# A change to a kernel

A Trainium2 kernel in Tile for eight cores. Each change is traced through the code before it is run; then its result is given, and at the end why.

## The inputs

From the reference program:

~~~python
D_MODEL = 2048
BATCH = 1
SEQ = 512
DEPTH = 1
CTX_LEN = 256
GRID_W = 64
D_MIX = D_MODEL
GLA_HEADS = 4
GLA_DK = 128
GLA_DV = 256
GLA_KW = GLA_HEADS * GLA_DK
GLA_VW = GLA_HEADS * GLA_DV
GATE_RANK = 16
GATE_NORM = 16.0
CHUNK = 64
CONV_W = D_MIX - GLA_VW
CONV_K = 3
FFN_HIDDEN = -(-8 * D_MODEL // (3 * 256)) * 256
IN_COLS = 2 * GLA_KW + 2 * GLA_VW + 2 * GATE_RANK + 3 * CONV_W
EPS = 1e-6
kernel_name = "hymba_style_gla_shortconv_flow_block"
_drawn_inputs = setup_float32
def setup_float32(seed: int = 0) -> dict:
    key = jax.random.key(0)
    ks = jax.random.split(key, 24)
    nrm = lambda k, shape, s: jax.random.normal(k, shape, jnp.float32) * s
    D, L = D_MODEL, DEPTH
    return {
        "x": nrm(ks[0], (BATCH, SEQ, D), 1.0),
        "c": nrm(ks[1], (BATCH, D), 1.0),
        "ctx": nrm(ks[2], (BATCH, CTX_LEN, D), 1.0),
        "c_ctx": nrm(ks[3], (D,), 1.0),
        "w_mod": nrm(ks[4], (L, D, 6 * D), 0.5 * D ** -0.5),
        "b_mod": nrm(ks[5], (L, 6 * D), 0.01),
        "norm1_g": 1.0 + nrm(ks[6], (L, D), 0.05),
        "norm2_g": 1.0 + nrm(ks[7], (L, D), 0.05),
        "w_in": nrm(ks[8], (L, D, IN_COLS), D ** -0.5),
        "w_gate_f": nrm(ks[9], (L, GATE_RANK, GLA_KW), GATE_RANK ** -0.5),
        "b_gate_f": nrm(ks[10], (L, GLA_KW), 0.1),
        "w_gate_b": nrm(ks[11], (L, GATE_RANK, GLA_KW), GATE_RANK ** -0.5),
        "b_gate_b": nrm(ks[12], (L, GLA_KW), 0.1),
        "gla_norm_g": 1.0 + nrm(ks[13], (L, GLA_DV), 0.05),
        "conv_w": nrm(ks[14], (L, CONV_K, CONV_W), CONV_K ** -0.5),
        "w_out": nrm(ks[15], (L, D_MIX, D), D_MIX ** -0.5),
        "w_ffn_gate": nrm(ks[16], (L, D, FFN_HIDDEN), D ** -0.5),
        "w_ffn_up": nrm(ks[17], (L, D, FFN_HIDDEN), D ** -0.5),
        "w_ffn_down": nrm(ks[18], (L, FFN_HIDDEN, D), FFN_HIDDEN ** -0.5),
        "final_g": 1.0 + nrm(ks[19], (D,), 0.05),
    }
def setup_float32(seed=0):
    import zlib
    import numpy as np
    out = dict(_drawn_inputs(seed))
    spreads = {}
    factors = {'ctx': 3.25,
     'c_ctx': 4.959,
     'b_mod': 3.826,
     'norm2_g': 3.762,
     'w_gate_f': 3.641,
     'b_gate_f': 8.0,
     'w_gate_b': 3.18,
     'b_gate_b': 8.0,
     'gla_norm_g': 7.403}
    for name, (base, spread) in spreads.items():
        noise = np.random.default_rng([zlib.crc32(name.encode()), seed]).standard_normal(out[name].shape)
        drawn = base * np.exp(spread * noise) if base else spread * noise
        out[name] = __import__('jax').numpy.asarray(drawn.astype(out[name].dtype))
    for name, factor in factors.items():
        out[name] = (out[name] * factor).astype(out[name].dtype)
    return out
def setup_inputs():
    return {k: jnp.asarray(v).astype(jnp.bfloat16) for k, v in setup_float32(0).items()}
~~~

## The kernel

This version passes the check below. Parts that the changes do not touch are left out, as marked.

~~~python
import concourse.bass as bass
from concourse import mybir
AX = ("core_a", "core_b", "hbm")
G = [list(range(8))]
ACT = mybir.ActivationFunctionType
ALU = mybir.AluOpType
BF = mybir.dt.bfloat16
F32 = mybir.dt.float32
D = 2048
EPS = 1e-6
def input_shard_spec():
    return {
        "norm1_g": (None, AX),
        "norm2_g": (None, AX),
        "w_gate_f": (None, None, ("core_a", "core_b")),
        "b_gate_f": (None, ("core_a", "core_b")),
        "w_gate_b": (None, None, ("core_a", "core_b")),
        "b_gate_b": (None, ("core_a", "core_b")),
        "gla_norm_g": (None, "hbm"),
        "conv_w": (None, None, AX),
        "w_out": (None, None, AX),
        "w_ffn_down": (None, None, AX),
        "final_g": (AX,),
    }
def kernel(tc, ins, outs):
    nc = tc.nc
    V, S, T, GP, SP = nc.vector, nc.scalar, nc.tensor, nc.gpsimd, nc.sync
    KB = 1024
    pid = SP.partition_id()
    pidg = GP.partition_id()
    from contextlib import ExitStack
    with ExitStack() as es:
        ar = es.enter_context(tc.sbuf_pool(name="arena", bufs=1))
        ps = es.enter_context(tc.psum_pool(name="psum", bufs=8))
        region = {"M": [172 * KB, 195 * KB], "E": [195 * KB, 208 * KB - 32], "L": [195 * KB, 208 * KB - 32],
                  "C": [164 * KB, 172 * KB], "A": [122 * KB, 148 * KB]}
        placed = {}
        def at(off, shape, dt, name, bufs=None):
            return ar.tile(shape, dt, name=name, tag=name, offset=off, bufs=bufs)
        def sb(shape, dt, name, bufs=1, r="M"):
            if name not in placed:
                n = 1
                for v_ in shape[1:]:
                    n *= v_
                n *= 4 if dt == F32 else 2
                n = (n + 31) // 32 * 32 * bufs
                placed[name] = region[r][0]
                region[r][0] += n
                assert region[r][0] <= region[r][1], (name, r, region)
            return at(placed[name], shape, dt, name, bufs)
        def pt(shape, dt=F32, name="ps"):
            return ps.tile(shape, dt, name=name, tag="ps")
        x_d = ins["x"].rearrange("o (t p) d -> p (o t) d", p=128)
        ctx_d = ins["ctx"].rearrange("o (t p) d -> p (o t) d", p=128)
        wm_d = ins["w_mod"].rearrange("o (k p) (g c) -> p (o k) g c", p=128, g=6)
        wi_d = ins["w_in"].rearrange("o (k p) c -> p (o k) c", p=128)
        wo_d = ins["w_out"].rearrange("o (k p) c -> p (o k) c", p=128)
        wg_d = ins["w_ffn_gate"].rearrange("o (k p) c -> p (o k) c", p=128)
        wu_d = ins["w_ffn_up"].rearrange("o (k p) c -> p (o k) c", p=128)
        wd_d = ins["w_ffn_down"].rearrange("o (k p) c -> p (o k) c", p=128)
        out_d = outs[0].rearrange("o (t p) d -> p (o t) d", p=128)
        hist = []
        pe_last = [None]
        def pe(i):
            if pe_last[0] is not None:
                dep(i, pe_last[0])
            pe_last[0] = i
            return i
        def mm_(*a, **k):
            return pe(T.matmul(*a, **k))
        def tr_(*a, **k):
            return pe(T.transpose(*a, **k))
        def dep(after, before, sync=False):
            c = mybir.DependencyClass.Sync if sync else mybir.DependencyClass.NoSync
            r = mybir.DependencyReason.DATA if sync else mybir.DependencyReason.SCHED_ONLY
            tc.add_manual_dep(after.ins, before.ins.name, mybir.DependencyInfo(c, r), reason="order by hand")
        win = [6]
        def ld(out, in_, after=None):
            i = SP.dma_start(out=out, in_=in_)
            if len(hist) >= win[0]:
                dep(i, hist[-win[0]], True)
            if after is not None:
                dep(i, after, True)
            hist.append(i)
            return i
        S.preload_act_table_set("natural_log_exp_and_others")
        wA = at(24 * KB, [128, 16, 2, 256], BF, "wA")
        xr = at(40 * KB, [96, D], BF, "xr")
        def load_wA(k0, k1):
            for k in range(k0, k1, 4):
                for g in range(2):
                    SP.dma_start(out=wA[:, k : k + 4, g, :], in_=wm_d[:, k : k + 4, g, bass.ds(pid * 256, 256)])
        SP.dma_start(out=xr[0:64, :], in_=ins["x"].rearrange("o t d -> (o t) d")[bass.ds(pid * 64, 64), :])
        SP.dma_start(out=xr[64:96, :], in_=ins["ctx"].rearrange("o t d -> (o t) d")[bass.ds(pid * 32, 32), :])
        load_wA(0, 8)
        crow = sb([32, 128], BF, "crow")
        SP.dma_start(out=crow[0:16, :], in_=ins["c"].rearrange("o (k q) -> (o k) q", q=128))
        SP.dma_start(out=crow[16:32, :], in_=ins["c_ctx"].rearrange("(k q) -> k q", q=128))
        vrow = sb([22, 128], BF, "vrow")
        SP.dma_start(out=vrow[0:12, :], in_=ins["b_mod"].rearrange("o (g c) -> (o g) c", g=6)[:, bass.ds(pid * 256, 256)])
        load_wA(8, 16)
        w_in = {}
        wlr = at(72 * KB, [128, 16, 32], BF, "wlr")
        hcol = (pid // 2) * 128
        def load_in(name, off, col, after=None):
            w_in[name] = at(off, [128, 16, 128], BF, "w_" + name)
            for k in range(0, 16, 4):
                ld(w_in[name][:, k : k + 4, :], wi_d[:, k : k + 4, bass.ds(col, 128)], after=after)
        ident = sb([128, 128], BF, "ident")
        identf = sb([128, 128], F32, "identf")
        GP.memset(identf[:], 0.0)
        GP.affine_select(out=identf[:], in_=identf[:], compare_op=ALU.not_equal, fill=1.0, base=0,
                         pattern=[[-1, 128]], channel_multiplier=1)
        GP.tensor_copy(ident[:], identf[:])
        epsc = sb([128, 1], F32, "epsc")
        GP.memset(epsc[:], EPS)
        def rsqrt(o, i, tmp, scale=1.0):
            S.activation(tmp, i, ACT.Ln, scale=scale, bias=epsc[0 : i.shape[0], :])
            S.activation(o, tmp, ACT.Exp, scale=-0.5)
        GP.dma_start(out=vrow[12:14, :], in_=ins["norm1_g"].rearrange("o (i q) -> (o i) q", q=128))
        GP.dma_start(out=vrow[14:16, :], in_=ins["norm2_g"].rearrange("o (i q) -> (o i) q", q=128))
        GP.dma_start(out=vrow[16:17, :], in_=ins["b_gate_f"][:, :])
        GP.dma_start(out=vrow[17:18, :], in_=ins["b_gate_b"][:, :])
        GP.dma_start(out=vrow[18:19, :], in_=ins["gla_norm_g"][:, :])
        GP.dma_start(out=vrow[19:22, :], in_=ins["conv_w"].rearrange("o j c -> (o j) c"))
        wgt = sb([32, 2, 128], BF, "wgt")
        V.memset(wgt[:], 0.0)
        GP.dma_start(out=wgt[0:16, 0, :], in_=ins["w_gate_f"].rearrange("o r c -> (o r) c"))
        GP.dma_start(out=wgt[16:32, 1, :], in_=ins["w_gate_b"].rearrange("o r c -> (o r) c"))
# ... lines 130 to 132 left out
        GP.affine_select(out=maskf[:], in_=maskf[:], compare_op=ALU.is_ge, fill=0.0, base=0,
                         pattern=[[1, 128]], channel_multiplier=-1)
        GP.memset(maskf[0:64, 64:128], 0.0)
        GP.memset(maskb[:], 1.0)
        GP.affine_select(out=maskb[:], in_=maskb[:], compare_op=ALU.is_ge, fill=0.0, base=0,
                         pattern=[[-1, 128]], channel_multiplier=1)
# ... lines 139 to 148 left out
        GP.affine_select(out=sel4[:], in_=sel4[:], compare_op=ALU.is_ge, fill=0.0, base=0,
                         pattern=[[-2, 4]], channel_multiplier=1)
        GP.affine_select(out=sel4[:], in_=sel4[:], compare_op=ALU.is_ge, fill=0.0, base=1,
                         pattern=[[2, 4]], channel_multiplier=-1)
        bsel = sb([4, 4, 128], BF, "bsel", r="E")
        GP.memset(bsel[:], 1.0)
        GP.affine_select(out=bsel[:], in_=bsel[:], compare_op=ALU.is_equal, fill=0.0, base=0,
                         pattern=[[-1, 4], [0, 128]], channel_multiplier=1)
# ... lines 157 to 164 left out
        hm = at(104 * KB, [128, 16, 64], BF, "hm")
        hmc = at(106 * KB, [128, 16, 32], BF, "hmc")
# ... lines 167 to 198 left out
        for k in range(16):
            for g in range(2):
                for i in range(2):
                    mm_(pm[g][i][:], lhsT=wA[:, k, g, i * 128 : i * 128 + 128], rhs=csT[:, :, k],
                             start=k == 0, stop=k == 15)
        ab = sb([128, 2, 2, 2], F32, "ab")
        for i in range(2):
            V.tensor_scalar(ab[:, i, 0, :], pm[1][i][:], bsc1[:, i : i + 1], vec[:, 12 + i : 13 + i], ALU.add, ALU.mult)
            abl = V.tensor_scalar(ab[:, i, 1, :], pm[0][i][:], vec[:, i : i + 1], None, ALU.add)
        aball = sb([128, 8, 2, 2, 2], F32, "aball")
        ld(wlr[:], wi_d[:, :, 3072:3104], after=abl)
        load_in("v", 68 * KB, pid * 128 + 1024, after=abl)
        load_in("k", 73 * KB, hcol + 512)
        load_in("q", 77 * KB, hcol)
        load_in("g", 81 * KB, pid * 128 + 2048)
        win[0] = 4
        load_in("cc", 85 * KB, pid * 128 + 4128)
        load_in("cx", 89 * KB, pid * 128 + 5152)
        load_in("cb", 93 * KB, pid * 128 + 3104)
        xown = sb([128, 4, 256], BF, "xown", r="E")
        ld(xown[:], x_d[:, :, bass.ds(pid * 256, 256)])
        rows = sb([1, 2, 256], BF, "rows")
        ld(rows[:, 0, :], ins["b_mod"][:, bass.ds(pid * 256 + 5 * D, 256)])
        ld(rows[:, 1, :], ins["final_g"].rearrange("(o c) -> o c", o=1))
        wm3 = at(0, [128, 16, 3, 256], BF, "wm3")
        for g in range(3):
            for k in range(0, 16, 4):
                ld(wm3[:, k : k + 4, g, :], wm_d[:, k : k + 4, 2 + g, bass.ds(pid * 256, 256)])
        with tc.collective(replica_groups=G, shared_outs=[hx[:], aball[:]], sems=3) as cc:
            n = [cc.remote_dma_broadcast_einops(hx[:, :, half * 8 : half * 8 + 8, :], hm[:, half * 8 : half * 8 + 8, :],
                                                remote_sem=cc.sems[half], repeat="R p k t -> S p R k t")
                 for half in range(2)]
            na = cc.remote_dma_broadcast_einops(aball[:].rearrange("p r i k w -> p r (i k w)"),
                                                ab[:].rearrange("p i k w -> p (i k w)"),
                                                remote_sem=cc.sems[2], repeat="R p f -> S p R f")
            for half in range(2):
                cc.wait_inc(cc.sems[half], n[half], acquire=[hx[:, :, half * 8 : half * 8 + 8, :]])
            cc.wait_inc(cc.sems[2], na, acquire=[aball[:]])
        def vec_of(kind, w, t):
            return aball[:].rearrange("p r i k w -> p (r i) k w")[:, :, kind, w].unsqueeze(2).to_broadcast([128, 16, t])
        wla = at(108 * KB, [128, 2, 16, 32], BF, "wla")
        b16 = at(110 * KB, [128, 2, 16], BF, "b16")
        for w in range(2):
            GP.tensor_tensor(wla[:, w], wlr[:], vec_of(0, w, 32), ALU.mult)
            GP.tensor_copy(b16[:, w, :], aball[:].rearrange("p r i k w -> p (r i) k w")[:, :, 1, w])
        lown = sb([32, 96], BF, "lown")
        lT = sb([32, 8, 96], BF, "lT", r="A")
        hT = at(44 * KB, [128, 16, 768], BF, "hT")
        def relayout(w, src, c0, n):
            for k in range(16):
                R, i = divmod(k, 2)
                o = hT[:, k, c0 : c0 + n].rearrange("p (r t) -> p r t", r=8)
                a_, b_ = aball[:, R, i, 0, w : w + 1], aball[:, R, i, 1, w : w + 1]
                if k % 3 == 2:
                    S.activation(o, src[:, :, k, :], ACT.Identity, scale=a_, bias=b_)
                else:
                    V.tensor_scalar(o, src[:, :, k, :], a_, b_, ALU.mult, ALU.add)
        pw = pt([128, 512])
        for i in range(14):
            mm_(pw[:], lhsT=ident[:], rhs=hm[:, 0:8, :], start=True, stop=True)
        relayout(0, hx, 0, 512)
        v_sb = sb([128, 6, 128], BF, "v_sb", r="A")
        def proj_v(p, t0, ts):
            for t in ts:
                for k in range(16):
                    mm_(p[:, t, :], lhsT=hT[:, k, (t0 + t) * 128 : (t0 + t) * 128 + 128], rhs=w_in["v"][:, k, :],
                        start=t == 0 and k == 0, stop=k == 15, skip_group_check=True)
        def proj(name, c0, n):
            p = pt([128, n])
            for k in range(16):
                mm_(p[:], lhsT=w_in[name][:, k, :], rhs=hT[:, k, c0 : c0 + n], start=k == 0, stop=k == 15)
            return p
        pvx = pt([128, 4, 128])
        proj_v(pvx, 0, [0, 1, 2, 3])
        S.copy(v_sb[:, 0:4, :], pvx[:])
        pl = pt([32, 98])
        for w, (src, c0, c1) in enumerate(((hm, 0, 64), (hmc, 64, 96))):
            for k in range(16):
                mm_(pl[:, c0:c1], lhsT=wla[:, w, k, :], rhs=src[:, k, :], start=w == 0 and k == 0, stop=k == 15,
                    skip_group_check=True)
        for k in range(16):
            mm_(pl[:, 96:98], lhsT=wlr[:, k, :], rhs=b16[:, :, k], start=False, stop=k == 15, skip_group_check=True)
        nlb = sb([32, 2], F32, "nlb")
        V.tensor_scalar_mul(nlb[:], pl[:, 96:98], -1.0)
        V.tensor_scalar(lown[:, 0:64], pl[:, 0:64], -1.0, nlb[:, 0:1], ALU.mult, ALU.add)
        V.tensor_scalar(lown[:, 64:96], pl[:, 64:96], -1.0, nlb[:, 1:2], ALU.mult, ALU.add)
        with tc.collective(replica_groups=G, shared_outs=[hc[:], lT[:]], sems=2) as cc:
            n1 = cc.remote_dma_broadcast_einops(hc[:], hmc[:], remote_sem=cc.sems[1], repeat="R p k t -> S p R k t")
            n0 = cc.remote_dma_broadcast_einops(lT[:], lown[:], remote_sem=cc.sems[0], repeat="R p f -> S p R f")
            cc.wait_inc(cc.sems[1], n1, acquire=[hc[:]])
            cc.wait_inc(cc.sems[0], n0, acquire=[lT[:]])
        wout = at(148 * KB, [128, 16, 256], BF, "wout")
        for k in range(0, 16, 4):
            ld(wout[:, k : k + 4, :], wo_d[:, k : k + 4, :])
        wgm = at(24 * KB, [128, 16, 640], BF, "wgm")
        wum = at(0, [128, 16, 640], BF, "wum")
        wgx = at(20 * KB, [128, 16, 128], BF, "wgx")
        wux = at(76 * KB, [128, 16, 128], BF, "wux")
        def load_ffn(dst, src, c0, c1, k0=0, k1=16, after=None):
            win[0] = 3 if c0 == 0 else 2
            for k in range(k0, k1, 4):
                ld(dst[:, k : k + 4, c0:c1], src[:, k : k + 4, bass.ds(pid * 640 + c0, c1 - c0)], after=after)
        win[0] = 3
        load_ffn(wgm, wg_d, 0, 256)
        load_ffn(wgm, wg_d, 256, 640, 0, 8)
        def exch(cc, items, order=None):
            k = len(items)
            n = [None] * k
            for i in order or list(range(k)) + [~i for i in range(k)]:
                dst, src, pat = items[i] if i >= 0 else items[~i]
                if i >= 0:
                    n[i] = cc.remote_dma_broadcast_einops(dst, src, remote_sem=cc.sems[i], repeat=pat or "R p f -> S p R f")
                else:
                    cc.wait_inc(cc.sems[~i], n[~i], acquire=[dst])
        fq = []
        def fill_proj(name, evict):
            hold = []
            def step(k):
                if k == 0:
                    hold.append(pt([128, 512]))
                mm_(hold[0][:], lhsT=w_in[name][:, k, :], rhs=hT[:, k, 0:512], start=k == 0, stop=k == 15)
                if k == 15:
                    evict(hold[0])
            fq.extend((lambda k=k: step(k)) for k in range(16))
        def fill(n):
            for _ in range(min(n, len(fq))):
                fq.pop(0)()
        SEG = [(0, 512), (512, 256)]
        gla = [dict() for _ in range(2)]
        for d in range(2):
# ... lines 329 to 331 left out
            gla[d]["dec"] = sb([128, 12], F32, f"dec{d}")
        def softplus():
            last = None
            for d in range(2):
                for seg in (1, 0):
                    c0, n = SEG[seg]
                    p = pt([128, n])
                    mm_(p[:], lhsT=wgt[:, d, :], rhs=lT[:, :, 0:64] if seg == 0 else lT[:, :, 64:96], start=True, stop=True)
                    last = S.activation(gla[d]["nla"][:, c0 : c0 + n], p[:], ACT.Softplus, bias=nbg[:, d : d + 1])
                    V.tensor_tensor_scan(gla[d]["cum"][:, c0 : c0 + n], smask[:, 0:n], gla[d]["nla"][:, c0 : c0 + n], 0.0,
                                         ALU.mult, ALU.add)
            dep(S.preload_act_table_set("natural_log_exp_and_others"), last, True)
        def gates():
            for d in range(2):
                g = gla[d]
                cu = g["cum"][:].rearrange("p (c t) -> p c t", t=64)
                ddc = g["dd"][:].rearrange("p (c t) -> p c t", t=64)
                last = cu[:, :, 63:64]
                S.activation(g["dec"][:], last.rearrange("p c o -> p (c o)"), ACT.Exp, scale=-1.0 / 16)
                base = (100 + 11 * d + (3 if d == 0 else 6)) * KB
                if d == 0:
                    V.tensor_tensor(ddc, cu, last.to_broadcast([128, 12, 64]), ALU.subtract)
                    src = g["cum"]
                else:
                    V.tensor_tensor(g["dd"][:], g["cum"][:], g["nla"][:], ALU.subtract)
                    V.tensor_tensor(g["nla"][:, 0:512].rearrange("p (c t) -> p c t", t=64),
                                    last[:, 0:8, :].to_broadcast([128, 8, 64]), ddc[:, 0:8, :], ALU.subtract)
                    src = g["nla"]
                g["ekd"] = at(base, [128, 768], BF, f"ekd{d}")
                g["ek"] = at(base + 1536, [128, 512], BF, f"ek{d}")
                S.activation(g["ekd"][:], g["dd"][:], ACT.Exp, scale=(1.0 if d == 0 else -1.0) / 16)
                S.activation(g["eq"][:], src[:, 0:512], ACT.Exp, scale=-1.0 / 16)
                S.activation(g["ek"][:], src[:, 0:512], ACT.Exp, scale=1.0 / 16)
        kT = sb([128, 768], BF, "kT", r="A")
        qT = sb([128, 512], BF, "qT", r="A")
        qe = [sb([128, 512], BF, f"qe{d}", r="A") for d in range(2)]
        ke = [sb([128, 512], BF, f"ke{d}", r="A") for d in range(2)]
        kd = [sb([128, 768], BF, f"kd{d}", r="A") for d in range(2)]
        kdt = [sb([128, 6, 128], BF, f"kdt{d}", r="A") for d in range(2)]
        sprev = [sb([128, 8, 128], BF, f"sprev{d}", r="A") for d in range(2)]
        scm = [sb([128, 4, 128], BF, f"scm{d}", r="A") for d in range(2)]
        dsp = [[None] * 12 for _ in range(2)]
        def k_evict(seg, p):
            c0, n = SEG[seg]
            sl = slice(c0, c0 + n)
            S.copy(kT[:, sl], p[:])
            for d in range(2):
                V.tensor_mul(kd[d][:, sl], kT[:, sl], gla[d]["ekd"][:, sl])
                if seg == 0:
                    V.tensor_mul(ke[d][:], kT[:, sl], gla[d]["ek"][:, 0:512])
        def k_states(seg, gap):
            c0, n = SEG[seg]
            nt = n // 128
            t0 = c0 // 128
            dp = [[pt([128, 4, 128]) for _ in range(2)]] * 2 if seg == 1 else [None, None]
            def turn(d):
                pk = pt([128, nt, 128], BF)
                for t in range(nt):
                    tr_(pk[:, t, :], kd[d][:, c0 + t * 128 : c0 + t * 128 + 128], ident[:])
                (V.tensor_copy if seg == 1 and d == 0 else S.copy)(kdt[d][:, t0 : t0 + nt, :], pk[:])
            def outer(d):
                if dp[d] is None:
                    dp[d] = [pt([128, 4, 128]) for _ in range(2)]
                o = 2 * d if seg == 1 else 0
                for t in range(nt):
                    for e in range(2):
                        b = e * 64
                        dsp[d][c0 // 64 + 2 * t + e] = dp[d][e][:, o + t, :]
                        mm_(dp[d][e][:, o + t, :], lhsT=kdt[d][b : b + 64, t0 + t, :],
                            rhs=v_sb[b : b + 64, t0 + t, :], start=True, stop=True)
            turn(0)
            fill(gap)
            turn(1)
            outer(0)
            fill(gap)
            outer(1)
        state = [None, None]
        seqs = ([8, 9, 10, 11] + list(range(8)), [11, 10, 9, 8] + list(range(7, -1, -1)))
        def recur(steps):
            for n in steps:
                for d in range(2):
                    c = seqs[d][n]
                    st = state[d]
                    if n >= 4:
                        S.copy(sprev[d][:, c, :], st[:])
                    if n == 11:
                        continue
                    new = sb([128, 128], F32, f"st{d}", bufs=3, r="A")
                    if st is None:
                        V.tensor_copy(new[:], dsp[d][c])
                    else:
                        V.scalar_tensor_tensor(new[:], st[:], gla[d]["dec"][:, c : c + 1], dsp[d][c], ALU.mult, ALU.add)
                    state[d] = new
        pkx = proj("k", 0, 512)
        relayout(1, hc, 512, 256)
        softplus()
        gates()
        pq = proj("q", 0, 512)
        pvc = pt([128, 2, 128])
        proj_v(pvc, 4, [0, 1])
        S.copy(v_sb[:, 4:6, :], pvc[:])
        pkc = proj("k", 512, 256)
        k_evict(1, pkc)
        k_evict(0, pkx)
        S.mul(qT[:], pq[:], 128 ** -0.5)
        for d in range(2):
            V.tensor_mul(qe[d][:], qT[:], gla[d]["eq"][:])
        pg = proj("g", 0, 512)
        gs = sb([128, 512], BF, "gs", r="C")
        silu = S.activation(gs[:], pg[:], ACT.Silu)
        dep(S.preload_act_table_set("natural_log_exp_and_others"), silu, True)
        ccs = sb([128, 512], F32, "ge", r="C")
        up = sb([128, 8, 66], F32, "up", r="C")
        yv = sb([128, 8, 64], F32, "yv", r="C")
        yc = [sb([128, 256], BF, f"yc{h}", r="E") for h in range(2)]
        GP.memset(up[:], 0.0)
        done = {}
        def ev_cx(p):
            V.tensor_mul(up[:, :, 1:65], p[:].rearrange("p (r w) -> p r w", w=64), ccs[:].rearrange("p (r w) -> p r w", w=64))
            S.mul(yv[:], up[:, :, 1:65], vec[:, 20:21])
            V.scalar_tensor_tensor(yv[:], up[:, :, 0:64], vec[:, 19:20], yv[:], ALU.mult, ALU.add)
            V.scalar_tensor_tensor(yv[:], up[:, :, 2:66], vec[:, 21:22], yv[:], ALU.mult, ALU.add)
        def ev_cb(p):
            for h in range(2):
                done["yc"] = V.tensor_mul(yc[h][:], p[:, h * 256 : h * 256 + 256],
                                          yv[:].rearrange("p r w -> p (r w)")[:, h * 256 : h * 256 + 256])
        fill_proj("cc", lambda p: S.copy(ccs[:], p[:]))
        fill_proj("cx", ev_cx)
        fill_proj("cb", ev_cb)
        k_states(1, 3)
        recur(range(0, 4))
# ... lines 463 to 476 left out
        for d in range(2):
            for t in range(4):
                mm_(po[:, t * 128 : t * 128 + 128], lhsT=v_sb[:, t, :], rhs=scm[d][:, t, :], start=first, stop=False,
                    skip_group_check=True)
                first = False
        for n in range(8):
            for d in range(2):
                c = n if d == 0 else 7 - n
                mm_(po[:, c * 64 : c * 64 + 64], lhsT=sprev[d][:, c, :], rhs=qe[d][:, c * 64 : c * 64 + 64],
                    start=False, stop=n == 7 and d == 1, skip_group_check=True)
        osq = sb([128, 512], BF, "osq", r="E")
        S.activation(osq[:], po[:], ACT.Square)
        og = [sb([128, 256], BF, f"og{h}", r="E") for h in range(2)]
        for h in range(2):
            V.scalar_tensor_tensor(og[h][:], po[:, h * 256 : h * 256 + 256], vec[:, 18:19],
                                   gs[:, h * 256 : h * 256 + 256], ALU.mult, ALU.mult)
        fill(4)
        pss = pt([1, 512])
        mm_(pss[:], lhsT=onesb[:, 0:1], rhs=osq[:], start=True, stop=True)
        oss = sb([1, 512], F32, "oss", r="E")
        S.copy(oss[:], pss[:])
        mo = [at((156 + 4 * h) * KB, [128, 8, 256], BF, f"mo{h}") for h in range(2)]
        oss8 = sb([8, 512], F32, "oss8")
        xT = at(81 * KB, [128, 2, 512], BF, "xT")
        for i in range(2):
            p = pt([128, 512], BF)
            for t in range(4):
                tr_(p[:, t * 128 : t * 128 + 128], xown[:, t, i * 128 : i * 128 + 128], ident[:])
            V.tensor_copy(xT[:, i, :], p[:])
        fill(99)
        sh2a = sb([128, 8, 2], F32, "sh2a")
        sh2o = sb([128, 2], F32, "sh2o")
        mc = [at((68 + 4 * h) * KB, [128, 8, 256], BF, f"mc{h}") for h in range(2)]
        pr = pt([128, 6])
        pw = pt([128, 512])
        def warm(n):
            for _ in range(n):
                mm_(pw[:], lhsT=ident[:], rhs=xT[:, 0, :], start=True, stop=True)
        def gemv(g):
            for i in range(2):
                for k in range(16):
                    mm_(pr[:, g * 2 + i : g * 2 + i + 1], lhsT=wm3[:, k, g, i * 128 : i * 128 + 128],
                        rhs=csT[:, 0, k : k + 1], start=k == 0, stop=k == 15)
                    if k % 8 == 7 and g != 1:
                        warm(1)
        gemv(1)
        V.tensor_add(sh2o[:], pr[:, 2:4], vec[:, 6:8])
        with tc.collective(replica_groups=G, shared_outs=[t[:] for t in mo + mc + [oss8]], sems=5) as cc:
            exch(cc, [(mo[0][:], og[0][:], None), (oss8[:], oss[:], "R p f -> S (R p) f"), (mo[1][:], og[1][:], None),
                      (mc[0][:], yc[0][:], None), (mc[1][:], yc[1][:], None)],
                 [0, 1, 2, 3, 4, ~1, ~0, ~2, ~3, ~4])
        p4 = pt([4, 512])
        mm_(p4[:], lhsT=sel4[:], rhs=oss8[:], start=True, stop=True)
        r4 = at(100 * KB, [4, 512], BF, "r4")
        r4f = at(105 * KB, [4, 512], F32, "r4f")
        rsqrt(r4[:], p4[:], r4f[:])
        warm(2)
        gemv(0)
        rb = at(101 * KB, [128, 2, 4, 256], BF, "rb")
        for h in range(2):
            for j in range(2):
                p = pt([128, 2, 256])
                for e in range(2):
                    mm_(p[:, e, :], lhsT=bsel[:, 2 * j + e, :], rhs=r4[:, h * 256 : h * 256 + 256], start=True, stop=True)
                (S.copy if j == 0 else V.tensor_copy)(rb[:, h, 2 * j : 2 * j + 2, :], p[:])
        warm(2)
        gemv(2)
# ... lines 544 to 547 left out
        V.tensor_mul(s2[:], s2[:], vec[:, 14:16])
        load_ffn(wgm, wg_d, 256, 640, 8, 16, after=done["yc"])
        load_ffn(wum, wu_d, 0, 256)
        wgt2 = at(164 * KB, [128, 16, 256], BF, "wgt2")
        for k in range(0, 16, 4):
            ld(wgt2[:, k : k + 4, :], wm_d[:, k : k + 4, 5, bass.ds(pid * 256, 256)])
        xn = [sb([128, 2, 256], F32, f"xn{h}") for h in range(2)]
        mm = [sb([128, 2, 256], BF, f"mm{h}") for h in range(2)]
# ... lines 556 to 559 left out
        for h in range(2):
            for R in range(8):
                V.tensor_mul(mo[h][:, R, :], mo[h][:, R, :], rb[:, h, R // 2, :])
        xsq = {}
        for h in range(2):
            hs = slice(h * 256, h * 256 + 256)
            pmix = [pt([128, 256]) for _ in range(2)]
            for c, src in ((8, mc[h]), (0, mo[h])):
                for i in range(2):
                    for R in range(8):
                        mm_(pmix[i][:], lhsT=wout[:, c + R, i * 128 : i * 128 + 128], rhs=src[:, R, :],
                            start=c == 8 and R == 0, stop=c == 0 and R == 7)
            for i in range(2):
                V.scalar_tensor_tensor(xn[h][:, i, :], pmix[i][:], gt1[:, i : i + 1], xT[:, i, hs], ALU.mult, ALU.add)
                done["mm", h] = S.mul(mm[h][:, i, :], xn[h][:, i, :], s2[:, i : i + 1])
            for i in range(2):
                xsq[h, i] = at(107 * KB + 512 * (2 * h + i), [128, 256], BF, f"xsq{h}{i}")
                S.activation(xsq[h, i][:], xn[h][:, i, :], ACT.Square)
        def sums(h):
            p1 = pt([1, 256])
            for i in range(2):
                mm_(p1[:], lhsT=onesb[:, 0:1], rhs=xsq[h, i][:], start=i == 0, stop=i == 1)
            S.copy(ssr[h][:], p1[:])
        gt2b = sb([128, 256], F32, "gt2b")
        fgb = sb([128, 256], F32, "fgb")
        xtok = at(148 * KB, [128, 4, 256], F32, "xtok")
        def xtok_of(h):
            for t in range(2 * h, 2 * h + 2):
                p = pt([128, 256])
                for i in range(2):
                    tr_(p[:, i * 128 : i * 128 + 128], xn[t // 2][:, i, (t % 2) * 128 : (t % 2) * 128 + 128], identf[:])
                S.copy(xtok[:, t, :], p[:])
        def late_small():
            p = pt([128, 256])
            for k in range(16):
                mm_(p[:], lhsT=csT[:, 0, k : k + 1].to_broadcast([128, 128]), rhs=wgt2[:, k, :], start=k == 0, stop=False)
            mm_(p[:], lhsT=onesb[0:1, :], rhs=rows[:, 0, :], start=False, stop=True)
            S.copy(gt2b[:], p[:])
            p = pt([128, 256])
            mm_(p[:], lhsT=onesb[0:1, :], rhs=rows[:, 1, :], start=True, stop=True)
            S.copy(fgb[:], p[:])
# ... lines 601 to 604 left out
        with tc.collective(replica_groups=G, shared_outs=[t[:] for t in ss8 + [sh2a]] + [t[:, :, :, 0:256] for t in mall],
                           sems=5) as cc:
# ... lines 607 to 613 left out
        load_ffn(wum, wu_d, 256, 640, after=done["mm", 1])
# ... lines 615 to 622 left out
        def make_r2(h):
            p = pt([128, 256])
            mm_(p[:], lhsT=ones8[:], rhs=ss8[h][:], start=True, stop=True)
            rsqrt(r2[h][:], p[:], r2[h][:])
            half = bass.ds((pidg % 2) * 128, 128)
            GP.tensor_copy(h2t[h][:, :, 0:128], mall[h][:].rearrange("p r i t -> p (r i) t")[:, :, half])
            GP.tensor_copy(h2t[h][:, :, 128:129].rearrange("p (r i) o -> p r (i o)", i=2), sh2a[:])
            GP.tensor_copy(r2t[h][:], r2[h][:, half])
# ... lines 631 to 635 left out
        def glu(o, pg_, pu_, n, r):
            bi = sb([128, 2], F32, "bi", bufs=2, r="L")
            V.tensor_copy(bi[:, 0:1], pg_[:, n : n + 1])
            tg = sb([128, 256], F32, "y", bufs=4, r="L")
            V.tensor_mul(tg[:, 0:n], pg_[:, 0:n], r)
            sg = sb([128, 256], BF, "sg", bufs=3, r="L")
            silus.append(S.activation(sg[:, 0:n], tg[:, 0:n], ACT.Silu, bias=bi[:, 0:1]))
            V.tensor_copy(bi[:, 1:2], pu_[:, n : n + 1])
            tu = sb([128, 256], F32, "y", bufs=4, r="L")
            V.tensor_mul(tu[:, 0:n], pu_[:, 0:n], r)
            V.scalar_tensor_tensor(o, tu[:, 0:n], bi[:, 1:2], sg[:, 0:n], ALU.add, ALU.mult)
        def ffn_mm(h, j):
            pr_ = []
            for w in (wgm, wum):
                p = pt([128, 257])
                for k in range(16):
                    mm_(p[:], lhsT=w[:, k, j * 128 : j * 128 + 128], rhs=mall[h][:, k // 2, k % 2, 0:257], start=k == 0,
                             stop=k == 15)
                pr_.append(p)
            return pr_
        def ffn_glu(h, j, pr_):
            glu(acto[h][:, j, :], pr_[0], pr_[1], 256, r2[h][:])
        def ffn_up(h, j):
            ffn_glu(h, j, ffn_mm(h, j))
        def ffn_tail(h):
            pr_ = []
            for w in (wgx, wux):
                p = pt([128, 129])
                for k in range(16):
                    mm_(p[:], lhsT=w[:, k, :], rhs=h2t[h][:, k, :], start=k == 0, stop=k == 15)
                pr_.append(p)
            glu(actt[h][:], pr_[0], pr_[1], 128, r2t[h][:])
# ... lines 668 to 680 left out
        with tc.collective(replica_groups=G, shared_outs=[t[:] for t in acta + actx], sems=6) as cc:
# ... lines 682 to 708 left out
        with tc.collective(replica_groups=G, shared_outs=[t[:] for t in yall], sems=4) as cc:
# ... lines 710 to 728 left out
~~~

## The check

Each version is built for the chip and then run in the instruction-level simulator with its race detector on. The run must end, and the outputs must be finite and agree with the reference within bounds. A version can fail by a data race, a semaphore race, a deadlock, NaN or inf, wrong values, a read of memory that it has not written, or a refusal by the build. The simulator fills memory that was never written with NaN and refuses most reads of bytes that still belong to an earlier tile. Tile gives a tile its slot at its first write; tiles of one tag take their slots in the order in which the code first writes them, while other ready work may be reordered; a deadlock over slots is found when the kernel is built.

## Change 1, to the kernel above

~~~diff
--- before.py
+++ after.py
@@ -10,6 +10,8 @@
 EPS = 1e-6
 def input_shard_spec():
     return {
+        "x": (None, AX, None),
+        "ctx": (None, AX, None),
         "norm1_g": (None, AX),
         "norm2_g": (None, AX),
         "w_gate_f": (None, None, ("core_a", "core_b")),
@@ -26,8 +28,8 @@
     nc = tc.nc
     V, S, T, GP, SP = nc.vector, nc.scalar, nc.tensor, nc.gpsimd, nc.sync
     KB = 1024
-    pid = SP.partition_id()
     pidg = GP.partition_id()
+    pidv = V.partition_id()
     from contextlib import ExitStack
     with ExitStack() as es:
         ar = es.enter_context(tc.sbuf_pool(name="arena", bufs=1))
@@ -50,8 +52,6 @@
             return at(placed[name], shape, dt, name, bufs)
         def pt(shape, dt=F32, name="ps"):
             return ps.tile(shape, dt, name=name, tag="ps")
-        x_d = ins["x"].rearrange("o (t p) d -> p (o t) d", p=128)
-        ctx_d = ins["ctx"].rearrange("o (t p) d -> p (o t) d", p=128)
         wm_d = ins["w_mod"].rearrange("o (k p) (g c) -> p (o k) g c", p=128, g=6)
         wi_d = ins["w_in"].rearrange("o (k p) c -> p (o k) c", p=128)
         wo_d = ins["w_out"].rearrange("o (k p) c -> p (o k) c", p=128)
@@ -90,17 +90,19 @@
             for k in range(k0, k1, 4):
                 for g in range(2):
                     SP.dma_start(out=wA[:, k : k + 4, g, :], in_=wm_d[:, k : k + 4, g, bass.ds(pid * 256, 256)])
-        SP.dma_start(out=xr[0:64, :], in_=ins["x"].rearrange("o t d -> (o t) d")[bass.ds(pid * 64, 64), :])
-        SP.dma_start(out=xr[64:96, :], in_=ins["ctx"].rearrange("o t d -> (o t) d")[bass.ds(pid * 32, 32), :])
-        load_wA(0, 8)
+        SP.dma_start(out=xr[0:64, :], in_=ins["x"].rearrange("o t d -> (o t) d"))
+        SP.dma_start(out=xr[64:96, :], in_=ins["ctx"].rearrange("o t d -> (o t) d"))
         crow = sb([32, 128], BF, "crow")
         SP.dma_start(out=crow[0:16, :], in_=ins["c"].rearrange("o (k q) -> (o k) q", q=128))
         SP.dma_start(out=crow[16:32, :], in_=ins["c_ctx"].rearrange("(k q) -> k q", q=128))
+        wlr = at(72 * KB, [128, 16, 32], BF, "wlr")
+        SP.dma_start(out=wlr[:], in_=wi_d[:, :, 3072:3104])
+        pid = SP.partition_id()
+        load_wA(0, 8)
         vrow = sb([22, 128], BF, "vrow")
         SP.dma_start(out=vrow[0:12, :], in_=ins["b_mod"].rearrange("o (g c) -> (o g) c", g=6)[:, bass.ds(pid * 256, 256)])
         load_wA(8, 16)
         w_in = {}
-        wlr = at(72 * KB, [128, 16, 32], BF, "wlr")
         hcol = (pid // 2) * 128
         def load_in(name, off, col, after=None):
             w_in[name] = at(off, [128, 16, 128], BF, "w_" + name)
@@ -206,17 +208,13 @@
             V.tensor_scalar(ab[:, i, 0, :], pm[1][i][:], bsc1[:, i : i + 1], vec[:, 12 + i : 13 + i], ALU.add, ALU.mult)
             abl = V.tensor_scalar(ab[:, i, 1, :], pm[0][i][:], vec[:, i : i + 1], None, ALU.add)
         aball = sb([128, 8, 2, 2, 2], F32, "aball")
-        ld(wlr[:], wi_d[:, :, 3072:3104], after=abl)
-        load_in("v", 68 * KB, pid * 128 + 1024, after=abl)
-        load_in("k", 73 * KB, hcol + 512)
-        load_in("q", 77 * KB, hcol)
+        load_in("kq", 73 * KB, hcol + (pid % 2) * 512, after=abl)
+        load_in("v", 68 * KB, pid * 128 + 1024)
         load_in("g", 81 * KB, pid * 128 + 2048)
         win[0] = 4
         load_in("cc", 85 * KB, pid * 128 + 4128)
         load_in("cx", 89 * KB, pid * 128 + 5152)
         load_in("cb", 93 * KB, pid * 128 + 3104)
-        xown = sb([128, 4, 256], BF, "xown", r="E")
-        ld(xown[:], x_d[:, :, bass.ds(pid * 256, 256)])
         rows = sb([1, 2, 256], BF, "rows")
         ld(rows[:, 0, :], ins["b_mod"][:, bass.ds(pid * 256 + 5 * D, 256)])
         ld(rows[:, 1, :], ins["final_g"].rearrange("(o c) -> o c", o=1))
@@ -239,8 +237,8 @@
         wla = at(108 * KB, [128, 2, 16, 32], BF, "wla")
         b16 = at(110 * KB, [128, 2, 16], BF, "b16")
         for w in range(2):
-            GP.tensor_tensor(wla[:, w], wlr[:], vec_of(0, w, 32), ALU.mult)
-            GP.tensor_copy(b16[:, w, :], aball[:].rearrange("p r i k w -> p (r i) k w")[:, :, 1, w])
+            V.tensor_tensor(wla[:, w], wlr[:], vec_of(0, w, 32), ALU.mult)
+            V.tensor_copy(b16[:, w, :], aball[:].rearrange("p r i k w -> p (r i) k w")[:, :, 1, w])
         lown = sb([32, 96], BF, "lown")
         lT = sb([32, 8, 96], BF, "lT", r="A")
         hT = at(44 * KB, [128, 16, 768], BF, "hT")
@@ -249,13 +247,26 @@
                 R, i = divmod(k, 2)
                 o = hT[:, k, c0 : c0 + n].rearrange("p (r t) -> p r t", r=8)
                 a_, b_ = aball[:, R, i, 0, w : w + 1], aball[:, R, i, 1, w : w + 1]
-                if k % 3 == 2:
+                if k == 15 and w == 0:
+                    GP.tensor_scalar(o, src[:, :, k, :], a_, b_, ALU.mult, ALU.add)
+                elif k % 3 == 2:
                     S.activation(o, src[:, :, k, :], ACT.Identity, scale=a_, bias=b_)
                 else:
                     V.tensor_scalar(o, src[:, :, k, :], a_, b_, ALU.mult, ALU.add)
         pw = pt([128, 512])
-        for i in range(14):
+        for i in range(12):
             mm_(pw[:], lhsT=ident[:], rhs=hm[:, 0:8, :], start=True, stop=True)
+        pl = pt([32, 98])
+        for w, (src, c0, c1) in enumerate(((hm, 0, 64), (hmc, 64, 96))):
+            for k in range(16):
+                mm_(pl[:, c0:c1], lhsT=wla[:, w, k, :], rhs=src[:, k, :], start=w == 0 and k == 0, stop=k == 15,
+                    skip_group_check=True)
+        for k in range(16):
+            mm_(pl[:, 96:98], lhsT=wlr[:, k, :], rhs=b16[:, :, k], start=False, stop=k == 15, skip_group_check=True)
+        nlb = sb([32, 2], F32, "nlb")
+        V.tensor_scalar_mul(nlb[:], pl[:, 96:98], -1.0)
+        V.tensor_scalar(lown[:, 0:64], pl[:, 0:64], -1.0, nlb[:, 0:1], ALU.mult, ALU.add)
+        V.tensor_scalar(lown[:, 64:96], pl[:, 64:96], -1.0, nlb[:, 1:2], ALU.mult, ALU.add)
         relayout(0, hx, 0, 512)
         v_sb = sb([128, 6, 128], BF, "v_sb", r="A")
         def proj_v(p, t0, ts):
@@ -268,39 +279,11 @@
             for k in range(16):
                 mm_(p[:], lhsT=w_in[name][:, k, :], rhs=hT[:, k, c0 : c0 + n], start=k == 0, stop=k == 15)
             return p
-        pvx = pt([128, 4, 128])
-        proj_v(pvx, 0, [0, 1, 2, 3])
-        S.copy(v_sb[:, 0:4, :], pvx[:])
-        pl = pt([32, 98])
-        for w, (src, c0, c1) in enumerate(((hm, 0, 64), (hmc, 64, 96))):
-            for k in range(16):
-                mm_(pl[:, c0:c1], lhsT=wla[:, w, k, :], rhs=src[:, k, :], start=w == 0 and k == 0, stop=k == 15,
-                    skip_group_check=True)
-        for k in range(16):
-            mm_(pl[:, 96:98], lhsT=wlr[:, k, :], rhs=b16[:, :, k], start=False, stop=k == 15, skip_group_check=True)
-        nlb = sb([32, 2], F32, "nlb")
-        V.tensor_scalar_mul(nlb[:], pl[:, 96:98], -1.0)
-        V.tensor_scalar(lown[:, 0:64], pl[:, 0:64], -1.0, nlb[:, 0:1], ALU.mult, ALU.add)
-        V.tensor_scalar(lown[:, 64:96], pl[:, 64:96], -1.0, nlb[:, 1:2], ALU.mult, ALU.add)
         with tc.collective(replica_groups=G, shared_outs=[hc[:], lT[:]], sems=2) as cc:
+            n0 = cc.remote_dma_broadcast_einops(lT[:], lown[:], remote_sem=cc.sems[0], repeat="R p f -> S p R f")
             n1 = cc.remote_dma_broadcast_einops(hc[:], hmc[:], remote_sem=cc.sems[1], repeat="R p k t -> S p R k t")
-            n0 = cc.remote_dma_broadcast_einops(lT[:], lown[:], remote_sem=cc.sems[0], repeat="R p f -> S p R f")
+            cc.wait_inc(cc.sems[0], n0, acquire=[lT[:]])
             cc.wait_inc(cc.sems[1], n1, acquire=[hc[:]])
-            cc.wait_inc(cc.sems[0], n0, acquire=[lT[:]])
-        wout = at(148 * KB, [128, 16, 256], BF, "wout")
-        for k in range(0, 16, 4):
-            ld(wout[:, k : k + 4, :], wo_d[:, k : k + 4, :])
-        wgm = at(24 * KB, [128, 16, 640], BF, "wgm")
-        wum = at(0, [128, 16, 640], BF, "wum")
-        wgx = at(20 * KB, [128, 16, 128], BF, "wgx")
-        wux = at(76 * KB, [128, 16, 128], BF, "wux")
-        def load_ffn(dst, src, c0, c1, k0=0, k1=16, after=None):
-            win[0] = 3 if c0 == 0 else 2
-            for k in range(k0, k1, 4):
-                ld(dst[:, k : k + 4, c0:c1], src[:, k : k + 4, bass.ds(pid * 640 + c0, c1 - c0)], after=after)
-        win[0] = 3
-        load_ffn(wgm, wg_d, 0, 256)
-        load_ffn(wgm, wg_d, 256, 640, 0, 8)
         def exch(cc, items, order=None):
             k = len(items)
             n = [None] * k
@@ -362,8 +345,6 @@
                 S.activation(g["ekd"][:], g["dd"][:], ACT.Exp, scale=(1.0 if d == 0 else -1.0) / 16)
                 S.activation(g["eq"][:], src[:, 0:512], ACT.Exp, scale=-1.0 / 16)
                 S.activation(g["ek"][:], src[:, 0:512], ACT.Exp, scale=1.0 / 16)
-        kT = sb([128, 768], BF, "kT", r="A")
-        qT = sb([128, 512], BF, "qT", r="A")
         qe = [sb([128, 512], BF, f"qe{d}", r="A") for d in range(2)]
         ke = [sb([128, 512], BF, f"ke{d}", r="A") for d in range(2)]
         kd = [sb([128, 768], BF, f"kd{d}", r="A") for d in range(2)]
@@ -371,14 +352,17 @@
         sprev = [sb([128, 8, 128], BF, f"sprev{d}", r="A") for d in range(2)]
         scm = [sb([128, 4, 128], BF, f"scm{d}", r="A") for d in range(2)]
         dsp = [[None] * 12 for _ in range(2)]
-        def k_evict(seg, p):
+        def k_evict(seg, src):
             c0, n = SEG[seg]
             sl = slice(c0, c0 + n)
-            S.copy(kT[:, sl], p[:])
+            k_ = src[:, bass.ds((pidv // 2) * 2 + 1, 1), :].rearrange("p o t -> p (o t)")
             for d in range(2):
-                V.tensor_mul(kd[d][:, sl], kT[:, sl], gla[d]["ekd"][:, sl])
-                if seg == 0:
-                    V.tensor_mul(ke[d][:], kT[:, sl], gla[d]["ek"][:, 0:512])
+                V.tensor_mul(kd[d][:, sl], k_, gla[d]["ekd"][:, sl])
+            if seg == 0:
+                q_ = src[:, bass.ds((pidv // 2) * 2, 1), :].rearrange("p o t -> p (o t)")
+                for d in range(2):
+                    V.tensor_mul(ke[d][:], k_, gla[d]["ek"][:, 0:512])
+                    V.scalar_tensor_tensor(qe[d][:], q_, 128 ** -0.5, gla[d]["eq"][:], ALU.mult, ALU.mult)
         def k_states(seg, gap):
             c0, n = SEG[seg]
             nt = n // 128
@@ -422,24 +406,51 @@
                     else:
                         V.scalar_tensor_tensor(new[:], st[:], gla[d]["dec"][:, c : c + 1], dsp[d][c], ALU.mult, ALU.add)
                     state[d] = new
-        pkx = proj("k", 0, 512)
+        kqo = at(97 * KB, [128, 768], BF, "kqo")
+        kqx = at(148 * KB, [128, 8, 512], BF, "kqx")
+        kqc = at(77 * KB, [128, 8, 256], BF, "kqc")
+        xown = sb([64, 8, 256], BF, "xown", r="A")
+        S.copy(kqo[:, 0:512], proj("kq", 0, 512)[:])
+        softplus()
+        pvx = pt([128, 4, 128])
+        proj_v(pvx, 0, [0, 1])
         relayout(1, hc, 512, 256)
-        softplus()
+        S.copy(kqo[:, 512:768], proj("kq", 512, 256)[:])
+        with tc.collective(replica_groups=G, shared_outs=[kqx[:], kqc[:], xown[:]], sems=3) as cc:
+            n = [cc.remote_dma_broadcast_einops(kqx[:], kqo[:, 0:512], remote_sem=cc.sems[0], repeat="R p f -> S p R f"),
+                 cc.remote_dma_broadcast_einops(kqc[:], kqo[:, 512:768], remote_sem=cc.sems[1], repeat="R p f -> S p R f"),
+                 cc.remote_dma_broadcast_einops(xown[:], xr[0:64, :], remote_sem=cc.sems[2],
+                                                rearrange="R p (S f) -> S p R f")]
+            for i, dst in enumerate((kqx, kqc, xown)):
+                cc.wait_inc(cc.sems[i], n[i], acquire=[dst[:]])
         gates()
-        pq = proj("q", 0, 512)
+        proj_v(pvx, 0, [2, 3])
+        S.copy(v_sb[:, 0:4, :], pvx[:])
         pvc = pt([128, 2, 128])
         proj_v(pvc, 4, [0, 1])
         S.copy(v_sb[:, 4:6, :], pvc[:])
-        pkc = proj("k", 512, 256)
-        k_evict(1, pkc)
-        k_evict(0, pkx)
-        S.mul(qT[:], pq[:], 128 ** -0.5)
-        for d in range(2):
-            V.tensor_mul(qe[d][:], qT[:], gla[d]["eq"][:])
-        pg = proj("g", 0, 512)
+        k_evict(1, kqc)
+        k_evict(0, kqx)
+        wgm = at(24 * KB, [128, 16, 640], BF, "wgm")
+        wum = at(0, [128, 16, 640], BF, "wum")
+        wgx = at(20 * KB, [128, 16, 128], BF, "wgx")
+        wux = at(76 * KB, [128, 16, 128], BF, "wux")
+        def load_ffn(dst, src, c0, c1, k0=0, k1=16, after=None):
+            win[0] = 3 if c0 == 0 else 2
+            for k in range(k0, k1, 4):
+                ld(dst[:, k : k + 4, c0:c1], src[:, k : k + 4, bass.ds(pid * 640 + c0, c1 - c0)], after=after)
+        wout = at(148 * KB, [128, 16, 256], BF, "wout")
+        for k in range(0, 16, 4):
+            ld(wout[:, k : k + 4, :], wo_d[:, k : k + 4, :])
+        win[0] = 3
+        load_ffn(wgm, wg_d, 0, 256)
+        load_ffn(wgm, wg_d, 256, 640, 0, 8)
         gs = sb([128, 512], BF, "gs", r="C")
-        silu = S.activation(gs[:], pg[:], ACT.Silu)
-        dep(S.preload_act_table_set("natural_log_exp_and_others"), silu, True)
+        def ev_g(p):
+            silu = S.activation(gs[:], p[:], ACT.Silu)
+            dep(S.preload_act_table_set("natural_log_exp_and_others"), silu, True)
+        fill_proj("g", ev_g)
+        fill(16)
         ccs = sb([128, 512], F32, "ge", r="C")
         up = sb([128, 8, 66], F32, "up", r="C")
         yv = sb([128, 8, 64], F32, "yv", r="C")
@@ -497,11 +508,14 @@
         S.copy(oss[:], pss[:])
         mo = [at((156 + 4 * h) * KB, [128, 8, 256], BF, f"mo{h}") for h in range(2)]
         oss8 = sb([8, 512], F32, "oss8")
+        with tc.collective(replica_groups=G, shared_outs=[t[:] for t in mo + [oss8]], sems=3) as cc:
+            exch(cc, [(mo[0][:], og[0][:], None), (oss8[:], oss[:], "R p f -> S (R p) f"), (mo[1][:], og[1][:], None)],
+                 [0, 1, 2, ~1, ~0, ~2])
         xT = at(81 * KB, [128, 2, 512], BF, "xT")
         for i in range(2):
             p = pt([128, 512], BF)
-            for t in range(4):
-                tr_(p[:, t * 128 : t * 128 + 128], xown[:, t, i * 128 : i * 128 + 128], ident[:])
+            for R in range(8):
+                tr_(p[:, R * 64 : R * 64 + 64], xown[:, R, i * 128 : i * 128 + 128], ident[0:64, 0:64])
             V.tensor_copy(xT[:, i, :], p[:])
         fill(99)
         sh2a = sb([128, 8, 2], F32, "sh2a")
@@ -521,10 +535,8 @@
                         warm(1)
         gemv(1)
         V.tensor_add(sh2o[:], pr[:, 2:4], vec[:, 6:8])
-        with tc.collective(replica_groups=G, shared_outs=[t[:] for t in mo + mc + [oss8]], sems=5) as cc:
-            exch(cc, [(mo[0][:], og[0][:], None), (oss8[:], oss[:], "R p f -> S (R p) f"), (mo[1][:], og[1][:], None),
-                      (mc[0][:], yc[0][:], None), (mc[1][:], yc[1][:], None)],
-                 [0, 1, 2, 3, 4, ~1, ~0, ~2, ~3, ~4])
+        with tc.collective(replica_groups=G, shared_outs=[t[:] for t in mc], sems=2) as cc:
+            exch(cc, [(mc[0][:], yc[0][:], None), (mc[1][:], yc[1][:], None)])
         p4 = pt([4, 512])
         mm_(p4[:], lhsT=sel4[:], rhs=oss8[:], start=True, stop=True)
         r4 = at(100 * KB, [4, 512], BF, "r4")
@@ -564,11 +576,11 @@
         for h in range(2):
             hs = slice(h * 256, h * 256 + 256)
             pmix = [pt([128, 256]) for _ in range(2)]
-            for c, src in ((8, mc[h]), (0, mo[h])):
+            for c, src in ((0, mo[h]), (8, mc[h])):
                 for i in range(2):
                     for R in range(8):
                         mm_(pmix[i][:], lhsT=wout[:, c + R, i * 128 : i * 128 + 128], rhs=src[:, R, :],
-                            start=c == 8 and R == 0, stop=c == 0 and R == 7)
+                            start=c == 0 and R == 0, stop=c == 8 and R == 7)
             for i in range(2):
                 V.scalar_tensor_tensor(xn[h][:, i, :], pmix[i][:], gt1[:, i : i + 1], xT[:, i, hs], ALU.mult, ALU.add)
                 done["mm", h] = S.mul(mm[h][:, i, :], xn[h][:, i, :], s2[:, i : i + 1])
~~~

### Trace

1. The diff, hunk by hunk.
   - Spec: `x` and `ctx` are split by token over `AX`, giving 64 and 32 rows per core.
   - Ids: `pidv` is added on the vector engine, `pid` moves below the first DMAs, and `x_d`, `ctx_d` go.
   - Head DMAs: `xr` is read without `pid`, and `wlr` (72 KB) is loaded early with no `after=abl`.
   - Projections: `w_in["kq"]` at 73 KB replaces "k" and "q"; the `xown` load goes.
   - `wla`, `b16` move from GP to V, and GP takes k=15 of `relayout(0)`.
   - `pl`, `lown` move ahead of `relayout(0)`; the hc/lT sends and waits swap; the `wout` and `wgm` loads move later.
   - `kT`, `qT` go. `k_evict` reads SBUF through a `pidv` slice and makes `qe`.
   - New `kqo` (97 KB), `kqx` (148 KB), `kqc` (77 KB), `xown` (region A), and a three-semaphore collective.
   - `pvx` is filled in two parts, and "g" goes through `fq`.
   - The mo/oss8 exchange splits from mc, `xT` is made of 64-row transposes, and `pmix` takes mo before mc.

2. Sharding. `xr[0:64, :]` takes all of `ins["x"]`, now [1, 64, 2048], and `xr[64:96, :]` takes 32 rows. Shard order over `AX` is the core order, as for `norm1_g`, so core R holds tokens 64R to 64R+63, the rows the old `pid * 64` selected. `x_d` has its only printed reader removed.

3. Is `pid` defined before use? `load_wA` closes over it and is first called after `pid = SP.partition_id()`. `hcol` and `vrow` follow. Closed.

4. Early `wlr`. It occupies 72 to 73 KB, 16*32*2 = 1024 bytes. "v" ends at 72 and "kq" begins at 73. Could a scratch tile of the setup share those bytes, so that holding `wlr` until `wla` blocks it? The setup's tiles are partly left out (167 to 198): down. No printed tile first written before `wla` overlaps them; the later `mc[1]` at 72 KB comes after the last `wlr` reader, the `pl` matmuls.

5. Which core makes what? The column is `hcol + (pid % 2) * 512`. Core 0 gets 0 (q of head 0), core 1 gets 512 (k of head 0), core 4 gets 256 (q of head 2), core 7 gets 384+512 = 896 (k of head 3). `k_evict` on core 7 reads k at (7//2)*2+1 = 7 and q at 6; on core 4, 5 and 4. These match the producers. The slice is in the free dimension, so partitions still come from dim 0.

6. Bytes of the new tiles.
   - `kqo` is 1536 bytes at 97 KB; `w_cb` ends at 97 KB, so the two are disjoint.
   - `kqc` is 8*256*2 = 4096 bytes, 77 to 81 KB: the old q slot, below `w_g` at 81.
   - `kqx` is 8*512*2 = 8192 bytes, 148 to 156 KB. `wout` takes exactly those bytes, but its loads now come after `k_evict(0, kqx)`, so Tile makes them wait for the readers.
   - `wux` at 76 to 80 overlaps `kq` and `kqc`; its uses are in the later FFN part.

7. Region A, 26 KiB = 26624 bytes. lT 1536, v_sb 1536, qe 2048, ke 2048, kd 3072, kdt 3072, sprev 4096, scm 2048, xown 4096 come to 23552. The two `st` tiles with three buffers of 512 add 3072, making 26624. The assertion uses `<=`, so this exact fit is accepted. Any further A tile in an unprinted line would trip it; none is printed. Region E only loses `xown`.

8. Who writes `xown`? The collective sends `xr[0:64, :]` with `"R p (S f) -> S p R f"`: core S receives `xown[p, R, f] = x[64R+p, 256S+f]`. The shape [64, 8, 256] agrees. `wgm` (24 to 44 KB) covers `xr` (40 to 44 KB), and its loads now stand below this collective; Tile makes them wait for its read of `xr`, so the bytes survive. Does `xr` still hold raw x? A norm that scaled it in place would spoil the residual. That is among the left-out lines (down); every printed write of `xr` is a load of x or ctx.

9. `xT`. For R=0, 3 and 7 the transposes fill columns 0, 192 and 448 of a [128, 512] bf16 bank, each from 64 partitions with a 64x64 identity. The token order is 64R+p, as needed for `xT[:, i, hs]`. Does a bf16 transpose mangle pairs? The Trainium skill's PSUM page says that with unit step, even runs and 4-byte starts every element lands at its own address; 64 is even and each start is 128R bytes. Closed.

10. Moves between engines. `GP.tensor_scalar` for k=15 reads `hx` and `aball` and writes `hT`, all SBUF, so no PSUM operand reaches GP. `wla` and `b16` on V read SBUF tiles starting at partition 0. In `scalar_tensor_tensor`, `q_` and `eq` start at partition 0 as well, giving no quadrant mismatch. The result is q * 128**-0.5 * eq, the old product.

11. The lT/hc collective. `lown` needs `pl`, which needs `wla`, `hm`, `hmc` and `b16`, all written earlier. Each send has its own semaphore, and each wait names its own count, `n0` with sems[0] and `n1` with sems[1]. Swapping the order joins no two counts.

12. Softplus before `relayout(1)`. It needs `lT`, acquired above. The `gla` buffers' placements are partly left out: down. Printed `hm`, `hmc`, `wla` have their last uses in `pl` or in the collective, ahead of softplus in code. `gates()` keeps its place after softplus, with the preload bound to the last Softplus by a sync edge.

13. `pvx` in parts. t=0 k=0 has start; t=1, 2 and 3 never do. t=2 and 3 run after the ctx "kq" projection and the collective. Does that projection's start clear `pvx`'s bits? It is another tile of `ps`, hence another bank, and the Trainium skill confines the clear to the output's bank. Columns of t=2, 3 still have clear bits and overwrite first. Correct sums.

14. PSUM slots, eight. First writes run: pw, pl, kq x, four softplus tiles, pvx, kq ctx, pvc, g. The ninth needs one of the first released: `pw` has no reader, and `pl` is read by three V operations that wait on nothing later. Only `pvx` stays open across others. The old code also kept `pkx` and `pq` open, so pressure falls. No cycle.

15. New collective on all cores. Its inputs depend on `relayout(1)`, fed by the previous collective, and on `xr`; none needs its own results. `gates` and `proj_v` [2, 3] do not feed it. `shared_outs` names all three destinations, each with its own semaphore. The 148 KB bytes are declared shared before remote writes land.

16. "g" through `fq`. The queue is empty before, so `fill(16)` pops exactly the 16 steps, and k=15 calls `ev_g`. `gs` is written before `og` reads it. cc, cx and cb are queued afterwards, 48 steps, leaving the `k_states` fills as they were.

17. Split exchange and `pmix`. `oss` and both `og` exist before the mo exchange, and `mo` sits at 156 to 164 KB, outside `wout`. In `exch`, order [0, 1, 2, ~1, ~0, ~2] waits only on counts already set. `mc` at 68 to 76 KB follows the last use of v and kq. `pmix[i]` starts at c=0, R=0 and stops at c=8, R=7; each i owns a bank, and `wout[:, c + R]` keeps pairing rows 0-7 with mo and 8-15 with mc.

18. Weighing. No printed line yields a fault. The riskiest new access is the late read of `xr` for `xown`, closed by the `wgm` loads being placed after that collective; what remains open is the unprinted norm, the setup scratch and the partly left-out placements of the `gla` buffers. Second is region A, full to the byte and admitted by `<=`. The forecast is that the version passes.

Verdict before the run: it passes the check (chance of passing: 75 in 100).

### Result

The version passed the check.

## Why change 1 passed

A near version deadlocked:

~~~text
concourse.bass_interp.DeadlockException: Deadlock detected!
Tile kqx_501 (needed by I-606, InstRemoteDMABroadcastHostgenTriggerAnt from kernel.py::433) is waiting for a slot of tag 'kqx' (without tag= or offset=, a tile's tag is its name) of pool 'arena' (bufs=1); live tiles on the bytes of that tag's free slots: wout_467.
Tile wgm_463 (needed by I-472, InstDMACopy from kernel.py::79) is waiting for a slot of tag 'wgm' (without tag= or offset=, a tile's tag is its name) of pool 'arena' (bufs=1); live tiles on the bytes of that tag's free slots: xr_106.
If tiles on the same bytes must be live at the same time, give one of them other bytes, for example with offset= or a larger ring window.
[cut]
~~~

From that version to this one:

~~~diff
--- before.py
+++ after.py
@@ -285,18 +285,4 @@
             cc.wait_inc(cc.sems[0], n0, acquire=[lT[:]])
             cc.wait_inc(cc.sems[1], n1, acquire=[hc[:]])
-        wgm = at(24 * KB, [128, 16, 640], BF, "wgm")
-        wum = at(0, [128, 16, 640], BF, "wum")
-        wgx = at(20 * KB, [128, 16, 128], BF, "wgx")
-        wux = at(76 * KB, [128, 16, 128], BF, "wux")
-        def load_ffn(dst, src, c0, c1, k0=0, k1=16, after=None):
-            win[0] = 3 if c0 == 0 else 2
-            for k in range(k0, k1, 4):
-                ld(dst[:, k : k + 4, c0:c1], src[:, k : k + 4, bass.ds(pid * 640 + c0, c1 - c0)], after=after)
-        wout = at(148 * KB, [128, 16, 256], BF, "wout")
-        for k in range(0, 16, 4):
-            ld(wout[:, k : k + 4, :], wo_d[:, k : k + 4, :])
-        win[0] = 3
-        load_ffn(wgm, wg_d, 0, 256)
-        load_ffn(wgm, wg_d, 256, 640, 0, 8)
         def exch(cc, items, order=None):
             k = len(items)
@@ -446,4 +432,18 @@
         k_evict(1, kqc)
         k_evict(0, kqx)
+        wgm = at(24 * KB, [128, 16, 640], BF, "wgm")
+        wum = at(0, [128, 16, 640], BF, "wum")
+        wgx = at(20 * KB, [128, 16, 128], BF, "wgx")
+        wux = at(76 * KB, [128, 16, 128], BF, "wux")
+        def load_ffn(dst, src, c0, c1, k0=0, k1=16, after=None):
+            win[0] = 3 if c0 == 0 else 2
+            for k in range(k0, k1, 4):
+                ld(dst[:, k : k + 4, c0:c1], src[:, k : k + 4, bass.ds(pid * 640 + c0, c1 - c0)], after=after)
+        wout = at(148 * KB, [128, 16, 256], BF, "wout")
+        for k in range(0, 16, 4):
+            ld(wout[:, k : k + 4, :], wo_d[:, k : k + 4, :])
+        win[0] = 3
+        load_ffn(wgm, wg_d, 0, 256)
+        load_ffn(wgm, wg_d, 256, 640, 0, 8)
         gs = sb([128, 512], BF, "gs", r="C")
         def ev_g(p):
~~~

The easiest place to break was shared arena bytes. `kqx` sits at 148 KB, exactly where `wout` sits, and `wgm` (24 to 44 KB) covers `xr` (40 to 44 KB). The change makes `xr` live longer, because the new collective sends `xr[0:64, :]` into `xown`.

Tile gives a tile its slot at its first write and frees the bytes once its accessors are done, so whichever tile on the same bytes is written first in code order must be able to finish first. Here `wout = at(148 * KB, ...)`, `wgm = at(24 * KB, ...)` and their loads stand after `k_evict(0, kqx)` and after the collective that reads `xr`. Both earlier tiles can then be released.

In the near version those loads stood right after the hc/lT collective. `wout` took 148 KB first, and its release hangs on the `pmix` matmuls, which descend from `kqx`; so `kqx` waited on `wout`. `wgm`'s load waited on `xr`, whose last reader is in the same collective that needs `kqx`. The message names both pairs: `kqx_501` behind live `wout_467`, and `wgm_463` behind live `xr_106`. Only the position of that block differs between the two versions.

On a chip. No chip run of this version is shown, and a pass in the simulator leaves that open.

The trace in hindsight. The forecast was right. Step 6 decided it: `wout`'s loads after `k_evict(0, kqx)`; step 8 has a second order, `wgm`'s loads after the send of `xr`; the near run shows that the first order matters. There `wgm` waited on `xr` only because the collective that reads `xr` was held up by `kqx`, so that run does not test the second order by itself. Step 14 holds on the printed lines: the ninth first write in its list is kq ctx, and before it `pw` has no reader and `pl` is read by three V operations that wait on nothing later. Steps 4, 8 and 12 rested partly on left-out lines; the pass settles those doubts for the simulator. Step 7's sum, 26624 bytes, recounts correctly.

To carry over. When a change gives a tile a later reader or adds a tile on bytes that another tile uses, check that the first write of the tile that takes those bytes next stands in the code after that last reader.
